# A change to a kernel

A Trainium2 kernel in Tile. Each change is traced through the code before it is run; then its result is given, and at the end why.

## The inputs

From the reference program:

~~~python
D_MODEL = 1024
BATCH = 1
SEQ = 2048
DEPTH = 2
N_MEM = 256
N_MIXERS = 2
N_A = (DEPTH + 1) // 2
N_B = DEPTH // 2
MIX_WIDTH = D_MODEL
MEM_HEADS = 4
MEM_HEAD_DIM = MIX_WIDTH // 4 // MEM_HEADS
MEM_WIDTH = MEM_HEADS * MEM_HEAD_DIM
MIXER_WIDTH = MIX_WIDTH - MEM_WIDTH
GLA_HEADS = 4
GLA_DV = MIXER_WIDTH // GLA_HEADS
GLA_DK = GLA_DV // 2
GLA_HK = GLA_HEADS * GLA_DK
GLA_GATE_RANK = 16
GLA_GATE_TAU = 16.0
GLA_CHUNK = 64
GLA_IN = 2 * GLA_HK + MIXER_WIDTH + GLA_GATE_RANK + MEM_WIDTH + MIX_WIDTH
DIL_GROUPS = ((128, 1), (512, 4), (2048, 16))
DIL_HEADS = 6
DIL_HEAD_DIM = MIXER_WIDTH // DIL_HEADS
DIL_IN = len(DIL_GROUPS) * 3 * MIXER_WIDTH + MEM_WIDTH + MIX_WIDTH
ROPE_THETA = 500000.0
ROPE_DIM = DIL_HEAD_DIM // 4
NORM_EPS = 1e-6
kernel_name = "hybrid_gla_dilated_memxattn"
_drawn_inputs = setup_inputs
def setup_inputs(seed: int = 0) -> dict:
    key = jax.random.key(seed)
    ks = jax.random.split(key, 16)
    f32 = jnp.float32
    nrm = lambda k, shape, scale: jax.random.normal(k, shape, f32) * scale
    return {
        "x": nrm(ks[0], (BATCH, SEQ, D_MODEL), 1.0),
        "mem": nrm(ks[1], (BATCH, N_MEM, D_MODEL), 1.0),
        "mem_norm_w": 1.0 + nrm(ks[2], (D_MODEL,), 0.02),
        "norm_w": 1.0 + nrm(ks[3], (DEPTH, D_MODEL), 0.02),
        "w_memkv": nrm(ks[4], (DEPTH, D_MODEL, 2 * MEM_WIDTH), D_MODEL ** -0.5),
        "w_out": nrm(ks[5], (DEPTH, MIX_WIDTH, D_MODEL), MIX_WIDTH ** -0.5),
        "w_in_a": nrm(ks[6], (N_A, D_MODEL, GLA_IN), D_MODEL ** -0.5),
        "w_gate_up": nrm(ks[7], (N_A, GLA_GATE_RANK, GLA_HK), GLA_GATE_RANK ** -0.5),
        "b_gate": nrm(ks[8], (N_A, GLA_HK), 0.1),
        "gla_norm_w": 1.0 + nrm(ks[9], (N_A, GLA_DV), 0.02),
        "w_in_b": nrm(ks[10], (N_B, D_MODEL, DIL_IN), D_MODEL ** -0.5),
        "final_norm_w": 1.0 + nrm(ks[11], (D_MODEL,), 0.02),
    }
def setup_inputs(seed=0):
    import zlib
    import numpy as np
    out = dict(_drawn_inputs(seed))
    spreads = {}
    factors = {'mem_norm_w': 8.0,
     'norm_w': 3.057,
     'b_gate': 2.872,
     'gla_norm_w': 5.984,
     'final_norm_w': 2.829}
    for name, (base, spread) in spreads.items():
        noise = np.random.default_rng([zlib.crc32(name.encode()), seed]).standard_normal(out[name].shape)
        drawn = base * np.exp(spread * noise) if base else spread * noise
        out[name] = __import__('jax').numpy.asarray(drawn.astype(out[name].dtype))
    for name, factor in factors.items():
        out[name] = (out[name] * factor).astype(out[name].dtype)
    return out
~~~

## The kernel

This version passes the check below. Parts that the changes do not touch are left out, as marked.

~~~python
import math
from contextlib import ExitStack
import concourse.bass as bass
import concourse.tile as tile
from concourse import mybir
F32 = mybir.dt.float32
F32R = mybir.dt.float32r
F16 = mybir.dt.float16
BF16 = mybir.dt.bfloat16
I32 = mybir.dt.int32
AF = mybir.ActivationFunctionType
ALU = mybir.AluOpType
AX = mybir.AxisListType
P = 128
T = 2048
D = 1024
KT = 8
NB = 16
EPS = 1e-6
HA = 4
DK = 96
# ... lines 22 to 28 left out
MANUAL = ("PE", "DVE", "Activation", "Pool")
SUMS_AT = (6, 8, 10, 12, 13, 14)
SWAP = [(i + 16) % 32 for i in range(32)]
def trunk(ctx, tc, a, out):
    nc = tc.nc
    PE, V, A, G, SY = nc.tensor, nc.vector, nc.scalar, nc.gpsimd, nc.sync
    uid = [0]
    def tl(pool, shape, dt, tag):
        uid[0] += 1
        return pool.tile(shape, dt, name=f"{tag}_{uid[0]}", tag=tag)
    def pool(name, bufs=1, side="left", space=None):
        kw = {"space": space} if space is not None else {"side": side}
        return tc.tile_pool(name=name, bufs=bufs, **kw)
    PS = bass.MemoryType.PSUM
    ps_mm = ctx.enter_context(pool("ps_mm", 2, space=PS))
    ps_tr = ctx.enter_context(pool("ps_tr", 2, space=PS))
    ps_g = ctx.enter_context(pool("ps_g", 2, space=PS))
    ps_o = ctx.enter_context(pool("ps_o", 1, space=PS))
    ps_x = ctx.enter_context(pool("ps_x", 1, space=PS))
    dram = ctx.enter_context(pool("dram", 1, space=bass.MemoryType.DRAM))
    cp = ctx.enter_context(pool("const", 1))
    sp = ctx.enter_context(pool("small", 4))
    stg = ctx.enter_context(pool("stg", 1))
    def bank(p_):
        return tl(p_, [P, 512], F32, p_.name)
# ... lines 54 to 58 left out
    ident = cload("ident", [P, P])
    id16 = tl(cp, [P, P], F16, "id16")
    V.tensor_copy(id16, ident)
    ones = tl(cp, [P, P], BF16, "ones")
# ... lines 63 to 65 left out
    def col(n=1):
        ncol[0] += n
        return cols[:, ncol[0] - n:ncol[0]]
    eps = col()
    G.memset(eps, EPS)
    tiny = col()
    G.memset(tiny, 2.0 ** -40)
    lscale = col()
# ... lines 74 to 76 left out
    def bcast_row(ap, n):
        return bass.AP(tensor=ap.tensor, offset=ap.offset, ap=[[0, P], [1, n]])
    def pow2(dst_s, dst_inv, src, lo, target):
        e = tl(sp, [P, 1], F32, "p2e")
        V.tensor_scalar(out=e, in0=src, scalar1=lo, scalar2=None, op0=ALU.max)
        V.tensor_scalar(out=e.bitcast(I32), in0=e.bitcast(I32), scalar1=0x7F800000,
                        scalar2=None, op0=ALU.bitwise_and)
        V.tensor_scalar(out=dst_inv, in0=e, scalar1=1.0 / target, scalar2=None, op0=ALU.mult)
        V.reciprocal(dst_s, dst_inv)
# ... lines 86 to 89 left out
    def norm_scale(raw, junk, cps, dve_sq=False):
        rm = tl(sp, [P, 2], F32, "rm")
# ... lines 92 to 98 left out
        rb = tl(sp, [P, 1], BF16, "rb")
        V.tensor_tensor(out=rb, in0=rm[:, 0:1], in1=rm[:, 1:2], op=ALU.add)
        tot = bank(cps)[:, 0:1]
        PE.matmul(tot, ones, rb, start=True, stop=True)
        s = tl(sp, [P, 1], F32, "ws")
        A.activation(out=s, in_=tot, func=AF.Ln, bias=tiny)
        A.activation(out=s, in_=s, func=AF.Exp, scale=-0.5, bias=lscale)
        V.tensor_scalar(out=s.bitcast(I32), in0=s.bitcast(I32), scalar1=0x7F800000, scalar2=None,
                        op0=ALU.bitwise_and)
        inv = col()
        V.reciprocal(inv, s)
        return s, inv
    def load_w(wt, srcs, n, invh, staging, tag, cps, dve_sq=False):
        raw = tl(staging, [P, KT, n], F32, tag)
        for c0, ap in srcs:
            m = ap.shape[1]
            v = ap.rearrange("(k p) n -> p k n", p=P)
            for k0 in (0, 4):
                SY.dma_start(raw[:, k0:k0 + 4, c0:c0 + m], v[:, k0:k0 + 4, :])
        s, inv = norm_scale(raw, [wt[:, 1, 4 * i:4 * i + 4, :].bitcast(BF16) for i in range(2)], cps, dve_sq)
        for i in range(2):
            ks = slice(4 * i, 4 * i + 4)
            A.activation(out=wt[:, 0, ks], in_=raw[:, ks], func=AF.Copy, scale=s)
            V.scalar_tensor_tensor(out=wt[:, 1, ks], in0=raw[:, ks], scalar=s, in1=wt[:, 0, ks],
                                   op0=ALU.mult, op1=ALU.subtract)
        if invh is not None:
            V.tensor_tensor(out=inv, in0=inv, in1=invh, op=ALU.mult)
        return inv
    def load_w256(ap, invh, wpool, spool=None, cps=None):
        wt = tl(wpool, [P, 2, KT, 256], F16, "w")
# ... lines 129 to 131 left out
        A.activation(out=t, in_=ss, func=AF.Ln, scale=1.0 / dim, bias=eps)
        A.activation(out=t, in_=t, func=AF.Exp, scale=-0.5)
# ... lines 134 to 137 left out
        A.activation(out=j, in_=x, func=AF.Square, accum_out=ss)
        return ss
    def split_T(src, n, emit):
        for k0 in range(0, n, 4):
            k1 = min(k0 + 4, n)
            t = bank(ps_tr)
            for k in range(k0, k1):
                PE.transpose(t[:, (k - k0) * P:(k - k0 + 1) * P], src[:, k * P:(k + 1) * P], ident)
            emit(k0, k1, t[:, :(k1 - k0) * P])
    def split_P(src, n, hl, pt):
        fl = hl.rearrange("p a n -> p (a n)")
        hi, lo = fl[:, :n], fl[:, n:2 * n]
        A.activation(out=hi, in_=src, func=AF.Copy)
# ... lines 151 to 155 left out
        PE.matmul(o, sh, mh, start=first, stop=False)
        PE.matmul(o, sh, ml, start=False, stop=False)
        PE.matmul(o, sl, mh, start=False, stop=last)
# ... lines 159 to 162 left out
    def mem_kv(i, memT, spools):
# ... lines 164 to 169 left out
        for j, w in ((0, wk), (1, wv)):
# ... lines 171 to 176 left out
            rm = tl(sp, [P, 1], BF16, "rb")
            V.tensor_reduce(out=rm, in_=t, axis=AX.X, op=ALU.max, apply_absolute_value=True)
            tot = colsum(rm)
# ... lines 180 to 199 left out
        V.tensor_scalar(out=sc, in0=iq, scalar1=invs[0], scalar2=0.125 / SQ, op0=ALU.mult, op1=ALU.mult)
# ... lines 201 to 206 left out
        A.activation(out=q2[:, :, 0, :], in_=tv, func=AF.Copy, scale=SQ)
        V.scalar_tensor_tensor(out=q2[:, :, 1, :], in0=tv, scalar=SQ, in1=q2[:, :, 0, :], op0=ALU.mult,
                               op1=ALU.subtract)
# ... lines 210 to 240 left out
    def mem_pv(mem, sd, om, po):
# ... lines 242 to 245 left out
        for hh in range(2):
            pth, ptl = ps[hh]
            for jj in range(2):
                j = hh * 2 + jj
                for m in range(2):
                    ts = slice((jj * 2 + m) * P, (jj * 2 + m + 1) * P)
# ... lines 252 to 256 left out
        V.reciprocal(den, den)
        V.tensor_scalar(out=den, in0=den, scalar1=ov, scalar2=None, op0=ALU.mult)
        A.activation(out=om, in_=o[:, 256:512], func=AF.Copy)
        V.tensor_tensor(out=om, in0=o[:, 0:256], in1=om, op=ALU.add)
        omv = om.rearrange("p (h d) -> p h d", h=4)
        V.tensor_tensor(out=omv, in0=omv, in1=den.unsqueeze(2).to_broadcast([P, 4, 64]), op=ALU.mult)
    def silu(ps, n, inv, neg, dst, wk, etag="e"):
        e = tl(wk, [P, 512], F32, etag)
        for c0 in range(0, n, 512 if len(inv) == 1 else 256):
            j = c0 // 256
            w = min(n, 512) if len(inv) == 1 else 256
            V.tensor_scalar(out=e[:, c0:c0 + w], in0=ps[:, c0:c0 + w], scalar1=neg[j], scalar2=87.0,
                            op0=ALU.mult, op1=ALU.min)
        A.activation(out=e[:, :n], in_=e[:, :n], func=AF.Exp)
        A.activation(out=e[:, :n], in_=e[:, :n], func=AF.Ln, bias=one1)
        A.activation(out=e[:, :n], in_=e[:, :n], func=AF.Exp, scale=-1.0)
        for c0 in range(0, n, 512 if len(inv) == 1 else 256):
            j = c0 // 256
            w = min(n, 512) if len(inv) == 1 else 256
            V.scalar_tensor_tensor(out=dst[:, c0:c0 + w], in0=ps[:, c0:c0 + w], scalar=inv[j],
                                   in1=e[:, c0:c0 + w], op0=ALU.mult, op1=ALU.mult)
    def neg_of(inv):
        t = col()
        V.tensor_scalar(out=t, in0=inv, scalar1=-1.0, scalar2=None, op0=ALU.mult)
        return t
    x, w_in_a, w_in_b = a["x"], a["w_in_a"], a["w_in_b"]
    hT_d = [tl(dram, [P, 2, KT, P], F16, f"hTd{b}") for b in range(NB)]
    og_d = [tl(dram, [P, 768], F32, f"ogd{b}") for b in range(NB)]
    x1_d = tl(dram, [T, D], F32, "x1d")
    o_d = [[tl(dram, [P, T], F32, f"od{h}_{g}") for g in range(3)] for h in range(6)]
    st_d = [tl(dram, [2, 3, T], F32, f"std{h}") for h in range(6)]
    f_d = [tl(dram, [4, 3, 512], F32, f"fd{h}") for h in range(6)]
    kv_d = tl(dram, [2, 4, P, 512], F16, "kvd")
    a21_d = tl(dram, [P, 2, 4, T // 2], F16, "a21d")
    s_d = {n: tl(dram, [P, 8, 2, 4, P], F16, n + "d") for n in ("S1", "S2", "S3", "S4")}
    v_d = {(hp, g, i): tl(dram, [P, 4, 2, 4, P], F16, f"vd{hp}_{g}_{i}") for hp in range(3) for g in range(3)
           for i in range(2)}
    sg_d = {h: tl(dram, [P, T], F32, f"sgd{h}") for h in range(8)}
    qm_d = [tl(dram, [P, 4, 512], F16, f"qmd{c}") for c in range(4)]
    br_d = [tl(dram, [P, 4, KT, P], F32, f"brd{c}") for c in range(4)]
    pa_ctx = ctx.enter_context(ExitStack())
    wp = pa_ctx.enter_context(pool("wpa", 5))
    ca = pa_ctx.enter_context(pool("ca", 1))
    sga = pa_ctx.enter_context(pool("sga", 1))
    cn = pa_ctx.enter_context(pool("cn", 1))
    def norm_w_scaled(i, p_, apply=True):
        nwb = tl(p_, [P, D], F32, f"nwb{i}")
        SY.dma_start(nwb, bcast_row(a["norm_w"][i], D))
        m = tl(sp, [P, 1], F32, "rm")
        V.tensor_reduce(out=m, in_=nwb, axis=AX.X, op=ALU.max, apply_absolute_value=True)
        s = tl(sp, [P, 1], F32, "ws")
        inv = col()
        pow2(s, inv, m, 2.0 ** -20, 2.0 ** 9)
        if not apply:
            s0 = col()
            V.tensor_copy(s0, s)
            return nwb, inv, s0
        V.tensor_scalar(out=nwb, in0=nwb, scalar1=s, scalar2=None, op0=ALU.mult)
        return nwb, inv
    with ExitStack() as c1:
        k1 = c1.enter_context(pool("k1", 2, "right"))
        k2 = c1.enter_context(pool("k2", 1, "right"))
        k0 = c1.enter_context(pool("k0", 1, "right"))
        w1 = c1.enter_context(pool("w1", 1, "right"))
        s1 = c1.enter_context(pool("s1", 1, "right"))
        def load_x(b):
# ... lines 323 to 351 stand in the diff
                xts[b + 1] = load_x(b + 1)
            hl = tl(k2, [P, 2, D], F16, "hl")
            ss = tl(sp, [P, 1], F32, "ss")
            A.activation(out=hl[:, 1].bitcast(BF16), in_=xt, func=AF.Square, accum_out=ss)
            yield
            r = rstd_of(ss, 1, D)
            V.scalar_tensor_tensor(out=xt, in0=xt, scalar=r, in1=nw0, op0=ALU.mult, op1=ALU.mult)
            yield
            A.activation(out=hl[:, 0], in_=xt, func=AF.Copy, scale=sh0)
            yield
            V.scalar_tensor_tensor(out=hl[:, 1], in0=xt, scalar=sh0, in1=hl[:, 0], op0=ALU.mult, op1=ALU.subtract)
            hT = tl(k1, [P, 2, KT, P], F16, "hT")
# ... lines 364 to 381 stand in the diff
            SY.dma_start(wraw[r0:r0 + 16, :], a["w_gate_up"])
            if r0 != 32:
                SY.dma_start(wraw[r0 + 16:r0 + 17, :], a["b_gate"])
# ... lines 385 to 395 stand in the diff
            G.memset(t.bitcast(F32), 0.0)
            G.memset(t[:, 16:17].bitcast(F32), 1.0)
            G.memset(t[:, 80:81].bitcast(F32), 1.0)
            gls.append(t)
        tr2 = tl(k0, [P, 2, P], F32, "tr2")
# ... lines 401 to 407 stand in the diff
        cmask = tl(k2, [P, P], I32, "cmask")
        SY.dma_start(cmask, a["cmask"])
        ATs = []
        for i in range(2):
            t = tl(k2, [P, 512], F32, f"AT{i}")
            G.memset(t, 0.0)
# ... lines 414 to 429 stand in the diff
            glT = d["glT"] = tl(k2, [96, P], F32R, "glT")
            V.tensor_copy(glT, t[:96, :P])
        def pre_v(d, j):
            if j == 0:
                d["p1"] = bank(ps_mm)
            o = d["p1"][:, j * 256:(j + 1) * 256]
            proj(o, d["hT"], (wv0, wv1)[j], 0, 256)
# ... lines 437 to 443 stand in the diff
            la = d["la"] = tl(k2, [P, 384], F32, "la")
            A.activation(out=la, in_=z[:, :384], func=AF.Abs)
            A.activation(out=la, in_=la, func=AF.Exp, scale=-1.0)
            A.activation(out=la, in_=la, func=AF.Ln, bias=one1)
            V.scalar_tensor_tensor(out=la, in0=z[:, :384], scalar=0.0, in1=la, op0=ALU.min,
                                   op1=ALU.subtract)
        def pre_la(d):
            d["lah"] = tl(k2, [P, 384], F32R, "lah")
            d["lal"] = tl(k2, [P, 384], F32R, "lal")
            A.activation(out=d["lah"], in_=d["la"], func=AF.Copy)
            V.tensor_tensor(out=d["lal"], in0=d["la"], in1=d["lah"].bitcast(F32), op=ALU.subtract)
        def pre_eb(d):
            bb = bank(ps_g)
            PE.matmul(bb[:, :384], tri, d["lah"], start=True, stop=False)
            PE.matmul(bb[:, :384], tri, d["lal"], start=False, stop=True)
            for nm, sg_ in (("enb", -1.0), ("eb", 1.0)):
                d[nm] = tl(k1, [P, 384], F32, nm)
                A.activation(out=d[nm], in_=bb[:, :384], func=AF.Exp, scale=sg_)
        def pre_elb(d):
            br = bank(ps_g)
            PE.matmul(br[:, :384], rev, d["lah"], start=True, stop=False)
            PE.matmul(br[:, :384], rev, d["lal"], start=False, stop=True)
            for h in range(HA):
                PE.matmul(br[:DK, 384 + 2 * h:386 + 2 * h], d["la"][:, h * DK:(h + 1) * DK], ind, start=True,
                          stop=True)
            d["elb"] = tl(k1, [P, 384], F32, "elb")
            d["dec"] = tl(k1, [DK, 8], F32, "dec")
            A.activation(out=d["elb"], in_=br[:, :384], func=AF.Exp)
            A.activation(out=d["dec"], in_=br[:DK, 384:392], func=AF.Exp)
        def scaled(dst, ps, inv):
            V.scalar_tensor_tensor(out=dst, in0=ps, scalar=inv, in1=dst, op0=ALU.mult, op1=ALU.mult)
        def pre_k(d):
# ... lines 476 to 490 stand in the diff
            scaled(d["eb"][:, 0:256], d["p3"][:, 0:256], iqs[:, 0:1])
        def heads(t):
            return t.rearrange("p (h n) -> p h n", h=HA)
        def gla_T(d):
            d0 = d["dec"].rearrange("p (h c) -> p h c", c=2)[:, :, 0:1].to_broadcast([DK, HA, P])
            t = bank(ps_tr)
            for h in range(HA):
                PE.transpose(t[:DK, h * P:(h + 1) * P], d["enb"][:, h * DK:(h + 1) * DK], ident)
            kT = d["kT"] = tl(k1, [DK, 512], F32, "kT")
            A.activation(out=kT, in_=t[:DK, :], func=AF.Copy)
            t = bank(ps_tr)
            for h in range(HA):
                PE.transpose(t[:DK, h * P:(h + 1) * P], d["eb"][:, h * DK:(h + 1) * DK], ident)
            qT = d["qT"] = tl(k1, [DK, 512], F32, "qT")
            A.activation(out=qT, in_=t[:DK, :], func=AF.Copy)
            qs = d["qs"] = tl(k1, [DK, 512], F32, "qs")
            V.tensor_tensor(out=heads(qs), in0=heads(t[:DK, :]), in1=d0, op=ALU.mult)
        def gla_A(d):
            am = bank(ps_g)
            for h in range(HA):
                hs_ = slice(h * P, (h + 1) * P)
                PE.matmul(am[:, hs_], d["kT"][:, hs_], d["qT"][:, hs_], start=True, stop=True)
            AT = d["AT"] = ATs[d["b"] % 2]
            V.copy_predicated(heads(AT), cmask.unsqueeze(1).to_broadcast([P, HA, P]), heads(am))
        def gla_o(d, S):
            v, elb, dec, AT, qs = (d[k] for k in ("v", "elb", "dec", "AT", "qs"))
            ob = d["ob"] = [bank(ps_o), bank(ps_x)]
            for h in range(HA):
                o = ob[h // 2][:, (h % 2) * DV:(h % 2 + 1) * DV]
                PE.matmul(o, AT[:, h * P:(h + 1) * P], v[:, h * DV:(h + 1) * DV], start=True, stop=False)
                PE.matmul(o, qs[:, h * P:(h + 1) * P], S[:, h, :], start=False, stop=True)
            Sn = tl(k1, [DK, HA, DV], F32, "S")
            for hp in range(2):
                t = bank(ps_g)
                for h in (2 * hp, 2 * hp + 1):
                    PE.matmul(t[:DK, (h % 2) * DV:(h % 2 + 1) * DV], elb[:, h * DK:(h + 1) * DK],
                              v[:, h * DV:(h + 1) * DV], start=True, stop=True)
                for h in (2 * hp, 2 * hp + 1):
                    V.scalar_tensor_tensor(out=Sn[:, h, :], in0=S[:, h, :], scalar=dec[:, 2 * h + 1:2 * h + 2],
                                           in1=t[:DK, (h % 2) * DV:(h % 2 + 1) * DV], op0=ALU.mult, op1=ALU.add)
            d["ss"] = tl(sp, [P, 4], F32, "ss4")
            oj = tl(k2, [P, DV], BF16, "oj")
            for h in range(HA):
                A.activation(out=oj, in_=ob[h // 2][:, (h % 2) * DV:(h % 2 + 1) * DV], func=AF.Square,
                             accum_out=d["ss"][:, h:h + 1])
            return Sn
        def gla_out(d):
            r4 = rstd_of(d["ss"], 4, DV)
            og = tl(k1, [P, 768], F32, "og")
            for h in range(HA):
                V.scalar_tensor_tensor(out=og[:, h * DV:(h + 1) * DV],
                                       in0=d["ob"][h // 2][:, (h % 2) * DV:(h % 2 + 1) * DV],
                                       scalar=r4[:, h:h + 1], in1=gnw, op0=ALU.mult, op1=ALU.mult)
            SY.dma_start(og_d[d["b"]], og)
        def mem_rows():
            mnw = tl(wp, [P, D], F32, "w")
            SY.dma_start(mnw, bcast_row(a["mem_norm_w"], D))
            mts = tl(sga, [P, 2, D], F32, "stg")
            for m in range(2):
                SY.dma_start(mts[:, m, :], a["mem"][m * P:(m + 1) * P, :])
            yield
            rs = []
            for m in range(2):
                ss = tl(sp, [P, 1], F32, "ss")
                A.activation(out=memT[:, 0:2].bitcast(BF16), in_=mts[:, m, :], func=AF.Square, accum_out=ss)
                yield
                rs.append(rstd_of(ss, 1, D))
            for m in range(2):
# ... lines 559 to 561 left out
                for k0_ in (0, 4):
# ... lines 563 to 565 left out
                    V.tensor_copy(memT[:, k0_:k0_ + 4, m * P:(m + 1) * P], t.rearrange("p (k n) -> p k n", n=P))
                    yield
        def mem_load(i):
            ws_ = []
            for j, sp_ in enumerate((stg, sga)):
                w = tl(sp_, [P, KT, 256], F32, "stg")
                SY.dma_start(w, a["w_memkv"][i, :, j * 256:(j + 1) * 256].rearrange("(k p) n -> p k n", p=P))
                ws_.append(w)
            return ws_
        def mem_steps(i, ws_, kv):
            invs = kvi[i]
            for j, w in enumerate(ws_):
                t = bank(ps_mm)
                for m in range(2):
                    for k in range(KT):
                        ms = slice(m * P, (m + 1) * P)
                        PE.matmul(t[:, m * 256:(m + 1) * 256], w[:, k, ms] if j == 0 else memT[:, k, ms],
                                  memT[:, k, :] if j == 0 else w[:, k, :], start=k == 0, stop=k == KT - 1)
                rm = tl(sp, [P, 1], BF16, "rb")
                V.tensor_reduce(out=rm, in_=t, axis=AX.X, op=ALU.max, apply_absolute_value=True)
                yield
                tot = colsum(rm)
                s = tl(sp, [P, 1], F32, "ws")
                inv = col()
                pow2(s, inv, tot, 2.0 ** -40, 2.0 ** 13)
                invs.append(inv)
                A.activation(out=kv[:, 2 * j, :], in_=t, func=AF.Copy, scale=s)
                V.scalar_tensor_tensor(out=kv[:, 2 * j + 1, :], in0=t, scalar=s, in1=kv[:, 2 * j, :],
                                       op0=ALU.mult, op1=ALU.subtract)
                yield
            SY.dma_start(kv_d[i].rearrange("j p n -> p j n"), kv)
        def w2_load(x):
            c0 = 1552 if x == 0 else 1808 + (x - 1) * 256
            raw = tl((stg, sga)[x % 2], [P, KT, 256], F32, "stg")
            v = w_in_a[:, c0:c0 + 256].rearrange("(k p) n -> p k n", p=P)
            for k0_ in (0, 4):
                SY.dma_start(raw[:, k0_:k0_ + 4, :], v[:, k0_:k0_ + 4, :])
            return raw
        def w2_steps(raw):
            wt = tl(wp, [P, 2, KT, 256], F16, "w")
            rm = tl(sp, [P, 2], F32, "rm")
            for i in range(2):
                ks = slice(4 * i, 4 * i + 4)
                A.activation(out=wt[:, 1, ks].bitcast(BF16), in_=raw[:, ks], func=AF.Square,
                             accum_out=rm[:, i:i + 1])
                yield
            rb = tl(sp, [P, 1], BF16, "rb")
            V.tensor_tensor(out=rb, in0=rm[:, 0:1], in1=rm[:, 1:2], op=ALU.add)
            yield
            tot = colsum(rb)
            s = tl(sp, [P, 1], F32, "ws")
            A.activation(out=s, in_=tot, func=AF.Ln, bias=tiny)
            A.activation(out=s, in_=s, func=AF.Exp, scale=-0.5, bias=lscale)
            V.tensor_scalar(out=s.bitcast(I32), in0=s.bitcast(I32), scalar1=0x7F800000, scalar2=None,
                            op0=ALU.bitwise_and)
            inv = col()
            V.reciprocal(inv, s)
            V.tensor_tensor(out=inv, in0=inv, in1=invh0, op=ALU.mult)
            yield
            for i in range(2):
                ks = slice(4 * i, 4 * i + 4)
                A.activation(out=wt[:, 0, ks], in_=raw[:, ks], func=AF.Copy, scale=s)
                yield
                V.scalar_tensor_tensor(out=wt[:, 1, ks], in0=raw[:, ks], scalar=s, in1=wt[:, 0, ks],
                                       op0=ALU.mult, op1=ALU.subtract)
            w2.append((wt, inv))
        blk = [dict(b=b) for b in range(NB)]
# ... lines 633 to 658 stand in the diff
        xts[2] = load_x(2)
        for _ in ga_steps(2):
            pass
        memT = tl(s1, [P, KT, NMEM], F32, "stg")
        kvi = [[], []]
        act = []
        def tick(k=1):
            for _ in range(k):
                if act:
                    if next(act[0], 0) is not None:
                        act.pop(0)
        c1.enter_context(tc.manual_schedule(engines={getattr(mybir.EngineType, e_) for e_ in MANUAL}))
        kvr = w2r = None
        for b in range(NB):
            n = blk_hT(b + 2) if b + 2 < NB else None
            m = blk[b + 1] if b + 1 < NB else None
            if b + 3 < NB:
                act.insert(0, ga_steps(b + 3))
            if b == 0:
                act.append(mem_rows())
            if b in (2, 11):
                kvr = mem_load(b // 11)
            if b == 3:
                kvs = mem_steps(0, kvr, tl(wp, [P, 4, 512], F16, "w"))
            if w2r is not None:
                act.append(w2_steps(w2r))
            w2r = w2_load(b - 5) if 5 <= b < 10 else None
            S = gla_o(blk[b], S)
            if b in (4, 5, NB - 1):
                next(kvs)
            if n:
                pre_gl(n)
            gla_out(blk[b])
            if n:
                pre_v(n, 0)
                pre_glT(n)
                tick(2)
                pre_v(n, 1)
                pre_z(n)
                pre_v_out(n)
            else:
                if b == NB - 2:
                    kvs = mem_steps(1, kvr, tl(k1, [P, 4, 512], F16, "x"))
                next(kvs)
# ... lines 703 to 705 left out
            if n:
                pre_la(n)
# ... lines 708 to 711 left out
            if n:
                pre_qk(n)
                tick(2)
                pre_eb(n)
                pre_k_out(n, "enb")
                pre_q(n)
                tick(2)
                pre_elb(n)
                pre_k_out(n, "elb")
                pre_qk_out(n)
                pre_q_out(n)
            if b in (3, 4):
                next(kvs)
# ... lines 725 to 733 left out
    with ExitStack() as c2:
        wo_p = c2.enter_context(pool("wo", 1, "right"))
        k1 = c2.enter_context(pool("a2k1", 2, "right"))
# ... lines 737 to 741 left out
        V.tensor_scalar(out=bmix, in0=bmix, scalar1=14.0, scalar2=None, op0=ALU.mult)
        bv = tl(sp, [P, 1], F32, "rm")
        V.tensor_scalar(out=bv, in0=kvi[0][1], scalar1=2.0 ** 14, scalar2=None, op0=ALU.mult)
        V.tensor_tensor(out=bmix, in0=bv, in1=bmix, op=ALU.max)
        mhs = ((stg, "stg"), (sga, "stg"))
        def a2_q(b):
            hT = tl(k1, [P, 2, KT, P], F16, "hT")
# ... lines 749 to 770 left out
        def a2_branch(b, om, sg, st):
# ... lines 772 to 784 left out
            def emit(k0, k1_, t):
                hi = bT[:, 0, k0:k1_, :].rearrange("p k n -> p (k n)")
                A.activation(out=hi, in_=t, func=AF.Copy)
                V.tensor_tensor(out=bT[:, 1, k0:k1_, :].rearrange("p k n -> p (k n)"), in0=t, in1=hi,
                                op=ALU.subtract)
            split_T(sg, KT, emit)
            return bT
        def a2_out(b, bT, it):
            cj = tl(sp, [P, 4], F32, "cj")
            V.tensor_scalar(out=cj, in0=iwo, scalar1=it, scalar2=None, op0=ALU.mult)
            xt = tl(k1, [P, D], F32, "x")
# ... lines 796 to 806 left out
        def a2_h2(b, xt):
# ... lines 808 to 817 left out
            def emit(k0, k1_, t):
                tv = t.rearrange("p (k n) -> p k n", n=P)
                hi = h2T[:, 0, k0:k1_, b * P:(b + 1) * P]
                A.activation(out=hi, in_=tv, func=AF.Copy)
                V.tensor_tensor(out=h2T[:, 1, k0:k1_, b * P:(b + 1) * P], in0=tv, in1=hi, op=ALU.subtract)
# ... lines 823 to 854 left out
        hT, om = a2_q(0)
        for j in range(4):
            wt = tl(wo_p, [P, 2, KT, 256], F16, f"wo{j}")
# ... lines 858 to 866 left out
        xt = None
        for b in range(NB):
            bT = a2_branch(b, om, gt[0], gt[1])
            it = gt[2]
            if b + 1 < NB:
                hT, om = a2_q(b + 1)
# ... lines 873 to 878 left out
            xt = xo
# ... lines 880 to 896 left out
    wp = c3.enter_context(pool("wpb", 6))
# ... lines 898 to 908 left out
        for k0 in (0, 4):
            SY.dma_start(d["raw"][:, k0:k0 + 4, j * P:(j + 1) * P], v[:, k0:k0 + 4, :])
    def pair_sq(d):
        d["w"] = [tl(wp, [P, 2, KT, P], F16, "w") for _ in range(d["m"])]
        d["rm"] = tl(sp, [P, 2], F32, "rm")
        for j in range(d["m"]):
            A.activation(out=d["w"][j][:, 1].bitcast(BF16), in_=d["raw"][:, :, j * P:(j + 1) * P], func=AF.Square,
                         accum_out=d["rm"][:, j:j + 1])
    def pair_sum(d, cps, common=False):
        n = d["n"] = 1 if common else d["m"]
        rb = tl(sp, [P, n], BF16, f"rb{n}")
        if common:
            V.tensor_tensor(out=rb, in0=d["rm"][:, 0:1], in1=d["rm"][:, 1:2], op=ALU.add)
        else:
            V.tensor_copy(rb, d["rm"][:, 0:n])
        tot = bank(cps)[:, 0:n]
        PE.matmul(tot, ones, rb, start=True, stop=True)
        d["sc"] = tl(sp, [P, n], F32, f"ws{n}")
        A.activation(out=d["sc"], in_=tot, func=AF.Ln, bias=tiny)
        A.activation(out=d["sc"], in_=d["sc"], func=AF.Exp, scale=-0.5, bias=lscale)
    def pair_scale(d):
        n, m, s = d["n"], d["m"], d["sc"]
        V.tensor_scalar(out=s.bitcast(I32), in0=s.bitcast(I32), scalar1=0x7F800000, scalar2=None,
                        op0=ALU.bitwise_and)
        inv = col(n)
        V.reciprocal(inv, s)
        V.tensor_scalar(out=inv, in0=inv, scalar1=invh1, scalar2=None, op0=ALU.mult)
# ... lines 936 to 942 left out
        A.activation(out=d["w"][j][:, 0], in_=d["raw"][:, :, j * P:(j + 1) * P], func=AF.Copy, scale=d["s"][j])
    def pair_lo(d, j):
        w = d["w"][j]
        V.scalar_tensor_tensor(out=w[:, 1], in0=d["raw"][:, :, j * P:(j + 1) * P], scalar=d["s"][j], in1=w[:, 0],
                               op0=ALU.mult, op1=ALU.subtract)
# ... lines 948 to 963 left out
    with ExitStack() as cv:
        cv.enter_context(tc.manual_schedule(engines={mybir.EngineType.PE}))
# ... lines 966 to 1004 left out
        COMBOS = ("B11", "T2", "T1", "T3", "B21", "T4", "B22")
        def set_raw(c0):
            raw = tl(stg, [P, KT, 256], F32, "stg")
# ... lines 1008 to 1016 left out
            V.tensor_tensor(out=d["inv"], in0=d["inv"], in1=invh1, op=ALU.mult)
# ... lines 1018 to 1031 left out
        def sblock(w, cc, sc, side, done):
            ops = {"A11": (0, 0), "A12": (0, 1), "A22": (1, 1), "S3": (1, 0)}
            def product(i, an):
                o = mm_bank()
                wt = w[COMBOS[i]]
# ... lines 1037 to 1069 left out
        def out_v(u, h, c, t):
            g = u[1]
            vh = tl(vv_, [P, 2, 512], F16, "vh")
            hi, lo = fold(vh[:, 0], g), fold(vh[:, 1], g)
# ... lines 1074 to 1137 left out
            V.scalar_tensor_tensor(out=sg, in0=t, scalar=wg4["inv"][0], in1=e, op0=ALU.mult, op1=ALU.mult)
# ... lines 1139 to 1178 left out
        after = None
        for n, (kind, key, c0) in enumerate(sets):
            if kind == "v":
                fsc[key] = col()
                V.tensor_scalar(out=fsc[key], in0=cur["inv"], scalar1=1.0 / SQ, scalar2=None, op0=ALU.mult)
# ... lines 1184 to 1228 left out
    c4.enter_context(tc.manual_schedule(engines={mybir.EngineType.PE}))
# ... lines 1230 to 1248 left out
    def evac(t, j, c, g, dst, X):
        r0 = 64 * (c // 2) + 32 * j
        A.activation(out=X[r0:r0 + 32, :], in_=t[0:32, :], func=AF.Copy)
        hi = gdst(dst[:, 0, :], g, c)
        A.activation(out=hi, in_=perm(t, g), func=AF.Copy, scale=SQ)
        V.scalar_tensor_tensor(out=gdst(dst[:, 1, :], g, c), in0=perm(t, g), scalar=SQ, in1=hi, op0=ALU.mult,
                               op1=ALU.subtract)
# ... lines 1256 to 1260 left out
        V.tensor_tensor(out=X, in0=X, in1=rope[0][:, cs], op=ALU.mult)
        return W
    def rope_b(g, X, W):
        V.tensor_tensor(out=W, in0=X, in1=W, op=ALU.add)
        A.activation(out=fold(X.bitcast(F16)[:, 0:512], g), in_=perm(W, g), func=AF.Copy, scale=SQ)
    def rope_c(c, g, dsts, X, W):
        hl = X.bitcast(F16).rearrange("p (a n) -> p a n", a=2)
        hi, lo = fold(hl[:, 0], g), fold(hl[:, 1], g)
        V.scalar_tensor_tensor(out=lo, in0=perm(W, g), scalar=SQ, in1=hi, op0=ALU.mult, op1=ALU.subtract)
# ... lines 1270 to 1274 left out
    def att_scores(hd, step, mid=None):
# ... lines 1276 to 1288 left out
        ws = []
        at = 0
        slots = []
        for jj, j in enumerate(js):
# ... lines 1293 to 1296 left out
            ks = slice((j + 1 - w) * P, (j + 1) * P)
# ... lines 1298 to 1300 left out
        at = 0
# ... lines 1302 to 1306 left out
        V.tensor_scalar(out=st[:, jc:jc + 2], in0=mx, scalar1=nsc, scalar2=LSP, op0=ALU.mult, op1=ALU.add)
        if mid:
            mid()
        at = 0
        for jj, j in enumerate(js):
            p_ = pm[:, at:at + ws[jj] * P]
            at += ws[jj] * P
            A.activation(out=p_, in_=p_, func=AF.Exp, scale=sc, bias=st[:, jc + jj:jc + jj + 1],
                         accum_out=st[:, ns + jc + jj:ns + jc + jj + 1])
# ... lines 1316 to 1370 left out
    def prep_load(h, c=None):
        n = P if c is None else 32
        l0 = 0 if c is None else 32 * c
        nm = tl(gk, [16, 3, P], F32, "nm")[:, :, 0:n]
# ... lines 1375 to 1378 left out
    def prep_mix(d):
        h, c, n, nm, dn = d
        mn = tl(gk, [16, P], F32, "mn")[:, 0:n]
        V.tensor_tensor(out=mn, in0=nm[:, 0, :], in1=nm[:, 1, :], op=ALU.min)
        V.tensor_tensor(out=mn, in0=mn, in1=nm[:, 2, :], op=ALU.min)
        for g in range(3):
            V.tensor_tensor(out=nm[:, g, :], in0=mn, in1=nm[:, g, :], op=ALU.subtract)
        A.activation(out=nm, in_=nm, func=AF.Exp)
        return h, c, n, nm, dn, mn
    def prep_out(h, c, n, nm, dn, mn):
        V.tensor_tensor(out=dn, in0=dn, in1=nm, op=ALU.mult)
        V.tensor_tensor(out=mn, in0=dn[:, 0, :], in1=dn[:, 1, :], op=ALU.add)
        V.tensor_tensor(out=mn, in0=mn, in1=dn[:, 2, :], op=ALU.add)
# ... lines 1392 to 1422 left out
        V.tensor_tensor(out=fb[:, 0], in0=o0.rearrange("p (l q) -> p q l", q=16),
                        in1=fb[:, 0], op=ALU.mult)
# ... lines 1425 to 1431 left out
        V.tensor_tensor(out=acc, in0=acc, in1=fb[:, 2], op=ALU.add)
        V.tensor_tensor(out=acc, in0=acc, in1=fb[:, 1], op=ALU.add)
        sv = sg.rearrange("p (l q) -> p q l", q=16)
        V.tensor_tensor(out=sv, in0=acc, in1=sv, op=ALU.mult)
# ... lines 1436 to 1489 left out
    with ExitStack() as c5:
        c5.enter_context(tc.manual_schedule(engines={getattr(mybir.EngineType, e_) for e_ in MANUAL}))
        chunk = None
        for s in range(NS):
            n, e = divmod(s, 8)
            def mid():
                if chunk:
                    evac(*chunk)
# ... lines 1498 to 1579 left out
    xts = []
# ... lines 1581 to 1590 left out
    def w_split(x, j, kh):
        ks = slice(4 * kh, 4 * kh + 4)
# ... lines 1593 to 1616 left out
    def load_x(p_):
        fs.setdefault(p_, dict(p=p_, t={})).update(x=xts[p_ % 4], ss=tl(sp, [P, 4], F32, "ss4"), n=0, e=tl(pk, [P, D], BF16, "pm"))
        SY.dma_start(fs[p_]["x"], x1v[p_])
# ... lines 1620 to 1641 left out
    def f_fin(d, parts):
# ... lines 1643 to 1645 left out
        ts = slice(d["p"] % 4 * P, (d["p"] % 4 + 1) * P)
# ... lines 1647 to 1651 left out
        A.activation(out=d["e"][:, cs], in_=d["x"][:, cs], func=AF.Square,
                     accum_out=d["ss"][:, d["n"]:d["n"] + 1])
        d["n"] += 1
    def f_end(d, w=D):
        tot = tl(sp, [P, 1], F32, "ss")
        V.tensor_reduce(out=tot, in_=d["ss"][:, :d["n"]], axis=AX.X, op=ALU.add)
        r = rstd_of(tot, 1, D)
        xt = d["x"]
# ... lines 1660 to 1822 left out
~~~

## The check

Each version is built for the chip and then run in the instruction-level simulator with its race detector on. The run must end, and the outputs must be finite and agree with the reference within bounds. A version can fail by a data race, a semaphore race, a deadlock, NaN or inf, wrong values, a read of memory that it has not written, or a refusal by the build. The simulator fills memory that was never written with NaN and refuses most reads of bytes that still belong to an earlier tile. Tile gives a tile its slot at its first write; tiles of one tag take their slots in the order in which the code first writes them, while other ready work may be reordered; a deadlock over slots is found when the kernel is built.

## Change 1, to the kernel above

~~~diff
--- before.py
+++ after.py
@@ -323,29 +323,85 @@
             xt = tl(k1, [P, D], F32, "x")
             SY.dma_start(xt, x[b * P:(b + 1) * P, :])
             return xt
-        def lw1(c0, n, spool, tag="stg"):
-            wt = tl(w1, [P, 2, KT, n], F16, f"w1_{c0}")
-            return wt, load_w(wt, [(0, w_in_a[:, c0:c0 + n])], n, invh0, spool, tag, ps_x, c0 != 1280)
-        xts = {0: load_x(0)}
-        nw0, invh0, sh0 = norm_w_scaled(0, k0, False)
-        def ga(b):
+        def ga_head(b, mid=None):
             xt = xts.pop(b)
-            if b > 0 and b + 1 < NB:
-                xts[b + 1] = load_x(b + 1)
             hl = tl(k2, [P, 2, D], F16, "hl")
             ss = tl(sp, [P, 1], F32, "ss")
             A.activation(out=hl[:, 1].bitcast(BF16), in_=xt, func=AF.Square, accum_out=ss)
             r = rstd_of(ss, 1, D)
+            if mid:
+                mid()
             V.scalar_tensor_tensor(out=xt, in0=xt, scalar=r, in1=nw0, op0=ALU.mult, op1=ALU.mult)
+            yield
             hT = tl(k1, [P, 2, KT, P], F16, "hT")
-            def emit(k0, k1_, t):
-                hi = hT[:, 0, k0:k1_, :].rearrange("p k n -> p (k n)")
-                A.activation(out=hi, in_=t, func=AF.Copy, scale=sh0)
-                V.scalar_tensor_tensor(out=hT[:, 1, k0:k1_, :].rearrange("p k n -> p (k n)"), in0=t,
-                                       scalar=sh0, in1=hi, op0=ALU.mult, op1=ALU.subtract)
-            split_T(xt, KT, emit)
+            ts = []
+            for k0_ in (0, 4):
+                t = bank(ps_tr)
+                for k in range(k0_, k0_ + 4):
+                    PE.transpose(t[:, (k - k0_) * P:(k - k0_ + 1) * P], xt[:, k * P:(k + 1) * P], ident)
+                ts.append(t)
+            his = [hT[:, 0, k0_:k0_ + 4, :].rearrange("p k n -> p (k n)") for k0_ in (0, 4)]
+            los = [hT[:, 1, k0_:k0_ + 4, :].rearrange("p k n -> p (k n)") for k0_ in (0, 4)]
+            A.activation(out=his[0], in_=ts[0], func=AF.Copy, scale=sh0)
+            yield
+            V.scalar_tensor_tensor(out=los[0], in0=ts[0], scalar=sh0, in1=his[0], op0=ALU.mult, op1=ALU.subtract)
+            A.activation(out=his[1], in_=ts[1], func=AF.Copy, scale=sh0)
+            yield
+            V.scalar_tensor_tensor(out=los[1], in0=ts[1], scalar=sh0, in1=his[1], op0=ALU.mult, op1=ALU.subtract)
             SY.dma_start(hT_d[b], hT)
-            return hT
+            hTs[b] = hT
+        def lw1_raw(c0, n, spool, tag="stg"):
+            raw = tl(spool, [P, KT, n], F32, tag)
+            v = w_in_a[:, c0:c0 + n].rearrange("(k p) n -> p k n", p=P)
+            for k0_ in (0, 4):
+                SY.dma_start(raw[:, k0_:k0_ + 4, :], v[:, k0_:k0_ + 4, :])
+            return dict(raw=raw, wt=tl(w1, [P, 2, KT, n], F16, f"w1_{c0}"))
+        def lw1_sq(d):
+            raw, wt = d["raw"], d["wt"]
+            rm = d["rm"] = tl(sp, [P, 2], F32, "rm")
+            A.activation(out=wt[:, 1, 0:4].bitcast(BF16), in_=raw[:, 0:4], func=AF.Square, accum_out=rm[:, 0:1])
+            V.tensor_tensor_reduce(out=wt[:, 1, 4:8].bitcast(BF16), in0=raw[:, 4:8], in1=raw[:, 4:8], scale=1.0,
+                                   scalar=0.0, op0=ALU.mult, op1=ALU.add, accum_out=rm[:, 1:2])
+        def lw1_sum(d):
+            rb = tl(sp, [P, 1], BF16, "rb")
+            V.tensor_tensor(out=rb, in0=d["rm"][:, 0:1], in1=d["rm"][:, 1:2], op=ALU.add)
+            tot = bank(ps_x)[:, 0:1]
+            PE.matmul(tot, ones, rb, start=True, stop=True)
+            s = d["s"] = tl(sp, [P, 1], F32, "ws")
+            A.activation(out=s, in_=tot, func=AF.Ln, bias=tiny)
+            A.activation(out=s, in_=s, func=AF.Exp, scale=-0.5, bias=lscale)
+        def lw1_scale(d):
+            s = d["s"]
+            V.tensor_scalar(out=s.bitcast(I32), in0=s.bitcast(I32), scalar1=0x7F800000, scalar2=None,
+                            op0=ALU.bitwise_and)
+            d["inv"] = col()
+            V.reciprocal(d["inv"], s)
+            V.tensor_tensor(out=d["inv"], in0=d["inv"], in1=invh0, op=ALU.mult)
+        def lw1_hi(d, i):
+            ks = slice(4 * i, 4 * i + 4)
+            A.activation(out=d["wt"][:, 0, ks], in_=d["raw"][:, ks], func=AF.Copy, scale=d["s"])
+        def lw1_lo(d, i):
+            ks = slice(4 * i, 4 * i + 4)
+            V.scalar_tensor_tensor(out=d["wt"][:, 1, ks], in0=d["raw"][:, ks], scalar=d["s"], in1=d["wt"][:, 0, ks],
+                                   op0=ALU.mult, op1=ALU.subtract)
+        def lw1_steps(d):
+            lw1_sq(d)
+            yield
+            lw1_sum(d)
+            lw1_scale(d)
+            yield
+            for i in range(2):
+                lw1_hi(d, i)
+                lw1_lo(d, i)
+                yield
+        hTs, xts = {}, {0: load_x(0)}
+        nw0 = tl(k0, [P, D], F32, "nwb0")
+        SY.dma_start(nw0, bcast_row(a["norm_w"][0], D))
+        d2 = lw1_raw(1280, 272, s1)
+        xts[1] = load_x(1)
+        nmx = tl(sp, [P, 1], F32, "rm")
+        nws = tl(sp, [P, 1], F32, "ws")
+        invh0, sh0 = col(), col()
         def ga_steps(b):
             xt = xts.pop(b)
             if b + 1 < NB:
@@ -364,18 +420,6 @@
             SY.dma_start_transpose(hT.rearrange("p a k n -> p (a k) n"), hl.rearrange("p a n -> p (a n)"))
             SY.dma_start(hT_d[b], hT)
             hTs[b] = hT
-        wv2, iv2 = lw1(1280, 272, s1)
-        hTs = {0: ga(0)}
-        xts[1] = load_x(1)
-        hTs[1] = ga(1)
-        wv0, iv0 = lw1(768, 256, stg)
-        wv1, iv1 = lw1(1024, 256, sga)
-        wk1, ik1 = lw1(512, 256, wp, "w")
-        wqk, iqk = lw1(256, 256, wp, "w")
-        wq0, iq0 = lw1(0, 256, wp, "w")
-        iqs = col(2)
-        for j, i_ in ((0, iq0), (1, iqk)):
-            V.tensor_scalar(out=iqs[:, j:j + 1], in0=i_, scalar1=DK ** -0.5, scalar2=None, op0=ALU.mult)
         wraw = tl(k0, [96, 384], F32, "wraw")
         G.memset(wraw, 0.0)
         for r0 in (0, 32, 64):
@@ -385,11 +429,14 @@
         gnw = tl(k2, [P, DV], F32, "gnw")
         SY.dma_start(gnw, bcast_row(a["gla_norm_w"][0], DV))
         bmix = col()
-        V.tensor_reduce(out=bmix, in_=gnw, axis=AX.X, op=ALU.max, apply_absolute_value=True)
+        def setup_g():
+            V.tensor_reduce(out=bmix, in_=gnw, axis=AX.X, op=ALU.max, apply_absolute_value=True)
         wgu = tl(k0, [96, 384], F32R, "wgu")
-        A.activation(out=wgu, in_=wraw, func=AF.Copy)
-        V.tensor_tensor(out=wgu[64:96, :], in0=wraw[64:96, :], in1=wgu[64:96, :].bitcast(F32),
-                        op=ALU.subtract)
+        def setup_w():
+            A.activation(out=wgu, in_=wraw, func=AF.Copy)
+            V.tensor_tensor(out=wgu[64:96, :], in0=wraw[64:96, :], in1=wgu[64:96, :].bitcast(F32),
+                            op=ALU.subtract)
+            V.tensor_copy(tr3, tr2)
         gls = []
         for i in range(2):
             t = tl(k0, [P, 96], F32R, f"gl{i}")
@@ -401,7 +448,6 @@
         SY.dma_start(tr2[:, 0], a["tri"])
         SY.dma_start(tr2[:, 1], a["rev"])
         tr3 = tl(k0, [P, 2, P], F32R, "tr3")
-        V.tensor_copy(tr3, tr2)
         tri, rev = tr3[:, 0], tr3[:, 1]
         ind = tl(k0, [P, 2], F32, "ind")
         SY.dma_start(ind, a["ind"])
@@ -414,16 +460,19 @@
             ATs.append(t)
         S = tl(k1, [DK, HA, DV], F32, "S")
         G.memset(S, 0.0)
+        d0, d1 = lw1_raw(768, 256, stg), lw1_raw(1024, 256, sga)
+        dk, dqk, dq = (lw1_raw(c0, 256, wp, "w") for c0 in (512, 256, 0))
+        wv2, wv0, wv1, wk1, wqk, wq0 = (d["wt"] for d in (d2, d0, d1, dk, dqk, dq))
         def pre_gl(d):
             v = d["v"] = tl(k1, [P, 768], F32, "v")
             p0 = bank(ps_mm)
             proj(p0[:, :272], d["hT"], wv2, 0, 272)
             gl = d["gl"] = gls[d["b"] % 2]
-            A.activation(out=gl[:, 0:16], in_=p0[:, 256:272], func=AF.Copy, scale=iv2)
-            V.scalar_tensor_tensor(out=gl[:, 32:48], in0=p0[:, 256:272], scalar=iv2,
+            A.activation(out=gl[:, 0:16], in_=p0[:, 256:272], func=AF.Copy, scale=d2["inv"])
+            V.scalar_tensor_tensor(out=gl[:, 32:48], in0=p0[:, 256:272], scalar=d2["inv"],
                                    in1=gl[:, 0:16].bitcast(F32), op0=ALU.mult, op1=ALU.subtract)
             V.tensor_copy(gl[:, 64:80], gl[:, 0:16].bitcast(F32))
-            A.activation(out=v[:, 512:768], in_=p0[:, :256], func=AF.Copy, scale=iv2)
+            A.activation(out=v[:, 512:768], in_=p0[:, :256], func=AF.Copy, scale=d2["inv"])
         def pre_glT(d):
             t = bank(ps_tr)
             PE.transpose(t[:96, :P], d["gl"].bitcast(F32), ident)
@@ -437,7 +486,7 @@
         def pre_v_out(d):
             for j in range(2):
                 A.activation(out=d["v"][:, j * 256:(j + 1) * 256], in_=d["p1"][:, j * 256:(j + 1) * 256],
-                             func=AF.Copy, scale=(iv0, iv1)[j])
+                             func=AF.Copy, scale=(d0, d1)[j]["inv"])
         def pre_z(d):
             z = bank(ps_g)
             PE.matmul(z[:, :384], d["glT"], wgu, start=True, stop=True)
@@ -476,15 +525,15 @@
             d["p2"] = bank(ps_mm)
             proj(d["p2"][:, 0:256], d["hT"], wk1, 0, 256)
         def pre_k_out(d, nm):
-            scaled(d[nm][:, 128:384], d["p2"][:, 0:256], ik1)
+            scaled(d[nm][:, 128:384], d["p2"][:, 0:256], dk["inv"])
         def pre_qk(d):
             d["p3"] = bank(ps_mm)
             proj(d["p3"][:, 256:512], d["hT"], wqk, 0, 256)
         def pre_qk_out(d):
             p3 = d["p3"]
-            scaled(d["enb"][:, 0:128], p3[:, 384:512], iqk)
+            scaled(d["enb"][:, 0:128], p3[:, 384:512], dqk["inv"])
             scaled(d["eb"][:, 256:384], p3[:, 256:384], iqs[:, 1:2])
-            scaled(d["elb"][:, 0:128], p3[:, 384:512], iqk)
+            scaled(d["elb"][:, 0:128], p3[:, 384:512], dqk["inv"])
         def pre_q(d):
             proj(d["p3"][:, 0:256], d["hT"], wq0, 0, 256)
         def pre_q_out(d):
@@ -633,26 +682,79 @@
         def blk_hT(b):
             blk[b]["hT"] = hTs.pop(b)
             return blk[b]
-        for b in range(2):
-            pre_gl(blk_hT(b))
-            pre_glT(blk[b])
-            pre_z(blk[b])
-            pre_la(blk[b])
-            pre_eb(blk[b])
-            pre_elb(blk[b])
-        for b in range(2):
-            for j in range(2):
-                pre_v(blk[b], j)
-            pre_v_out(blk[b])
+        start = ExitStack()
+        start.enter_context(tc.manual_schedule(engines={getattr(mybir.EngineType, e_) for e_ in MANUAL}))
+        wst = []
+        def wn(k=1):
+            for _ in range(k):
+                if wst:
+                    if next(wst[0], 0) is not None:
+                        wst.pop(0)
+        def nw_max():
+            V.tensor_reduce(out=nmx, in_=nw0, axis=AX.X, op=ALU.max, apply_absolute_value=True)
+        g0, g1 = ga_head(0, nw_max), ga_head(1)
+        next(g0)
+        pow2(nws, invh0, nmx, 2.0 ** -20, 2.0 ** 9)
+        V.tensor_copy(sh0, nws)
+        lw1_sq(d2)
+        next(g0)
+        lw1_sum(d2)
+        next(g0)
+        lw1_scale(d2)
+        lw1_hi(d2, 0)
+        next(g0, 0)
+        lw1_lo(d2, 0)
+        lw1_hi(d2, 1)
+        lw1_lo(d2, 1)
+        next(g1)
+        wst.append(lw1_steps(d0))
+        wn()
+        pre_gl(blk_hT(0))
+        setup_w()
+        next(g1)
+        pre_glT(blk[0])
+        next(g1)
+        next(g1, 0)
+        pre_z(blk[0])
+        wn()
+        pre_gl(blk_hT(1))
+        pre_la(blk[0])
+        wn(2)
+        pre_eb(blk[0])
+        pre_v(blk[0], 0)
+        wst += [lw1_steps(d1), lw1_steps(dk), lw1_steps(dqk), lw1_steps(dq)]
+        wn(2)
+        pre_glT(blk[1])
+        pre_elb(blk[0])
+        pre_z(blk[1])
+        wn(2)
+        pre_v(blk[0], 1)
+        pre_la(blk[1])
+        pre_v_out(blk[0])
+        wn(2)
+        pre_v(blk[1], 0)
+        pre_eb(blk[1])
+        wn(2)
+        pre_v(blk[1], 1)
+        setup_g()
+        pre_v_out(blk[1])
+        wn(2)
+        pre_elb(blk[1])
         for b in range(2):
             pre_k(blk[b])
+            wn(2)
             for nm in ("enb", "elb"):
                 pre_k_out(blk[b], nm)
+        wn(20)
+        iqs = col(2)
+        for j, i_ in ((0, dq["inv"]), (1, dqk["inv"])):
+            V.tensor_scalar(out=iqs[:, j:j + 1], in0=i_, scalar1=DK ** -0.5, scalar2=None, op0=ALU.mult)
         for b in range(2):
             pre_qk(blk[b])
             pre_q(blk[b])
             pre_qk_out(blk[b])
             pre_q_out(blk[b])
+        start.close()
         w2, wo = [], []
         gla_T(blk[0])
         gla_A(blk[0])
~~~

### Trace

1. The diff in order.
   - Hunk 1: `lw1` and `ga` go. `ga_head` comes, a generator with three yields, holding two `ps_tr` banks in `ts`, an `hT` tile and the `hl` junk. `load_w` is split into `lw1_raw/sq/sum/scale/hi/lo/steps`, touching `stg`, `sga`, `wp` tag `w`, the `w1_*` tags and `ps_x`. `nw0`, `nmx`, `nws`, `invh0` and `sh0` are made early.
   - Hunk 2: the eager weight loads and `iqs` leave this place.
   - Hunks 3 and 4: `setup_g` and `setup_w` defer the `bmix`, `wgu` and `tr3` writes.
   - Hunks 5 to 7: raw loads of `d0, d1, dk, dqk, dq`; the scales now come from `d["inv"]`.
   - Hunk 8: a startup under `manual_schedule` on PE, DVE, Activation and Pool interleaves `g0`, `g1`, the weight steps and the `pre_*` calls; `start.close()` ends it.

2. Are the weights written before use? `d2` takes `lw1_sq`, `lw1_sum`, `lw1_scale`, and both `hi`/`lo` halves before `pre_gl(blk_hT(0))`. `d2["inv"]` is set by `d["inv"] = col()` and multiplied by `invh0`, which `pow2(nws, invh0, nmx, ...)` wrote earlier on the same engine. `sh0` is written by `V.tensor_copy(sh0, nws)` before the second `next(g0)` reads it as `scale=sh0`. These names are in order.

3. Does `wn` advance and pop correctly? `lw1_steps` yields None four times (after the square, after the scale, and after each half), then the default 0 pops it. For `d0`: `wn()`, `wn()` and `wn(2)` spend the four yields. The first tick of the next `wn(2)` pops `d0`, and the second squares `d1`. So `wv0` is complete after the fourth tick, which is the `wn(2)` before `pre_v(blk[0], 0)`. That closes for `wv0`.

4. Is `wv1` complete before `pre_v(blk[0], 1)`? After the square of `d1`, the next `wn(2)`, following `pre_z(blk[1])`, does the sum/scale and the first half (`wt[:, :, 0:4]`). `pre_v(blk[0], 1)` then reads all of `wv1`, whose second half is written only by the following `wn(2)`. `proj` is left out, but it takes the whole weight and the products run over `KT` = 8 k-tiles. Recount: the tick list for `d0` is square (first `wn()`), sum/scale (second `wn()`), halves 0 and 1 (`wn(2)` after `pre_la(blk[0])`). Next come `wst +=` and `wn(2)`: pop, then `d1` square. Then `wn(2)`: `d1` sum/scale, `d1` half 0. The generator yields after `lw1_lo(d, 0)`, so half 1 does stand after `pre_v(blk[0], 1)` in program order. `wt[:, 1, 4:8]` then still holds the BF16 squares and `wt[:, 0, 4:8]` has never been written. This is a read of unwritten bytes, if the kernel gets that far.

5. Can the schedule reach that point? The `ps_tr` slots are next. The pool is `pool("ps_tr", 2, space=PS)`, and `bank` gives [128, 512] F32, that is 2048 bytes per partition, one bank. The pools total 2+2+2+1+1 = 8 banks, and the Trainium skill's PSUM page gives 8 banks per partition, so there is no ninth.
   - `g0` takes slot 0 (`ts[0]`) and slot 1 (`ts[1]`).
   - Their readers, `his[0]`, `los[0]`, `his[1]` and `los[1]`, are all issued by `next(g0, 0)`.
   - Both slots can then be freed; no hold remains from `g0`.

6. `g1` on the same tag. The first `next(g1)` stops after the `xt` scaling. The second `next(g1)` writes `ts[0]` and `ts[1]` by eight transposes into slots 0 and 1, issues `A.activation(out=his[0], in_=ts[0], ...)`, and yields. Still to be issued are `los[0]` reading `ts[0]`, `his[1]` reading `ts[1]`, and `los[1]` reading `ts[1]`. At this moment both slots are live.

7. The very next call is `pre_glT(blk[0])`: `t = bank(ps_tr)`, `PE.transpose(t[:96, :P], ...)`, then `V.tensor_copy(glT, t[:96, :P])`. This is the fifth `ps_tr` tile, and its first write needs slot 0 back. Slot 0 is released only after every accessor of `g1`'s `ts[0]`, and one of them is `V.scalar_tensor_tensor(out=los[0], in0=ts[0], ...)`, in the third `next(g1)`, after `pre_glT`. Slot 1 waits on `los[1]`, later still.

8. Can the vector engine run `los[0]` first? The block was entered with `manual_schedule` over `MANUAL = ("PE", "DVE", "Activation", "Pool")`, so the DVE stream is kept in written order: `tensor_copy(glT, t)` precedes `los[0]`. The Trainium skill's TensorE page also says that VectorE's queue is strict FIFO, so a waiting copy is not overtaken. The cycle is:
   - the glT transpose waits for the slot held by `ts[0]`;
   - that slot waits for `los[0]`;
   - `los[0]` stands behind `tensor_copy(glT)` on DVE;
   - the copy waits for the glT transpose.

   Nothing from another engine breaks it: `his[0]` can finish, but it is only one of the two readers.

9. Would the old order have met this? It ran `ga(1)` to its end before any `pre_glT`, so both banks had all their readers ahead of the glT transpose. The interleaving at the second yield is what puts a third `ps_tr` tile between a pair's write and its last read.

10. Remaining places, briefly. `setup_w` writes `wgu` and `tr3` before `pre_z` and `pre_eb`. The gate memsets precede `pre_gl`. `iqs` is written after `wn(20)`: by then at most 16 yields and four pops are left, so all the weights are done. `x` tag: `xts[0]` and `xts[1]` fill two slots, and `load_x(2)` follows their last reads. `setup_g` precedes the use of `bmix` in the later phase. `tensor_tensor_reduce` reads SBUF FP32 and writes SBUF BF16 with an FP32 sum; the Trainium skill does not say more on it.

11. Ranking. The slot cycle of steps 6 to 8 lies in the fixed order of the startup and is met as soon as the instructions are laid out, before the half-written `wv1` of step 4 could be read. The forecast is a deadlock over the two `ps_tr` slots, found while building; the `wv1` read comes second and would show only if DVE were free to hoist `los[0]`.

Verdict before the run: it deadlocks (chance of passing: 3 in 100).

### Result

The version deadlocked.

~~~text
DeadlockException: Deadlock detected!
Tile stg_252_1075 (needed by I-1076, InstDMACopy from kernel.py::599) is waiting for a slot of tag 'stg' of pool 'sga' (bufs=1); all of that tag's slots are held by stg_129_271.
Tile stg_305_1453 (needed by I-1454, InstDMACopy from kernel.py::621) is waiting for a slot of tag 'stg' of pool 'stg' (bufs=1); all of that tag's slots are held by stg_127_267.
Tile ps_tr_157_391 (needed by I-392, InstMatmult from kernel.py::478) is waiting for a slot of tag 'ps_tr' of pool 'ps_tr' (bufs=2); all of that tag's slots are held by ps_tr_155_380, ps_tr_156_385.
Tile hT_219_874 (needed by I-875, InstDmaTransposeAnt from kernel.py::420) is waiting for a slot of tag 'hT' of pool 'k1' (bufs=2); all of that tag's slots are held by hT_142_306, hT_154_379.
Tile x_281_1276 (needed by I-1277, InstDMACopy from kernel.py::324) is waiting for a slot of tag 'x' of pool 'k1' (bufs=2); all of that tag's slots are held by x_215_863, x_235_975.
If the tiles on a line above must be live at the same time, raise bufs= for their tag or give some of them another tag.
  line 1921, in kernel: with tile.TileContext(nc, schedule_with_timeline_sim=True) as tc, ExitStack() as ctx:
~~~

## Trying a fix

Steps 7 and 8 found it: `ps_tr_157_391`, needed by I-392, is the glT bank, and `ps_tr_155_380` and `ps_tr_156_385` are `g1`'s pair. `pre_glT(blk[0])` must follow that pair's last reads. Step 4's unfinished `wv1` also needs one more tick before `pre_v(blk[0], 1)`.

~~~diff
--- before.py
+++ after.py
@@ -713,7 +713,7 @@
         setup_w()
         next(g1)
-        pre_glT(blk[0])
         next(g1)
         next(g1, 0)
+        pre_glT(blk[0])
         pre_z(blk[0])
         wn()
@@ -728,5 +728,5 @@
         pre_elb(blk[0])
         pre_z(blk[1])
-        wn(2)
+        wn(3)
         pre_v(blk[0], 1)
         pre_la(blk[1])
~~~

With both `los` reads issued first, the glT bank can take a freed slot, and `pre_z(blk[0])` still follows its copy. `wn(3)` runs scale, half 0 and half 1 of `d1`. The later ticks then finish `dk` before `pre_k`, and `wn(20)` finishes `dq`. The other PSUM tags and the single `la`, `lah` and `glT` slots recount cleanly in written order. The main risk is a fault in unprinted lines that the deadlock hid. Chance of passing: 87 in 100.

The patched version passed the check.

The pass bears out that the slot cycle is gone. Moving `pre_glT(blk[0])` removes it, since `wn(3)` touches no `ps_tr` tile. No run tested either edit alone, so the pass does not show that `wn(3)` was needed, and its need rests partly on the left-out `proj`. The patch cures the fault for the check, though the patched version was not run on a chip. It gives up starting the glT transpose before `g1`'s last two steps. Calling `pre_glT(blk[0])` before the second `next(g1)` is another place that the code shows; no run tested it.

## Why change 1 failed

The check's text says that a tile takes its slot at its first write. A slot comes back only after the last use of the tile that holds it. Under `manual_schedule` a freeing read on one of the engines it is entered with cannot move ahead of a waiting instruction written before it on that engine. Before the change `ga(1)` ran to its end before any `pre_glT`.

The second fault has its own rule: every half of a weight must be written before the first product that reads it. The old `lw1(1024, 256, sga)` finished `wv1` in one call, ahead of every `pre_v`.

On a chip. The build stops while the instructions are being ordered, so no program exists and nothing reaches a chip.

The trace in hindsight. Steps 6 to 8 decided it, and they hold against the message.

Step 11 is too narrow where it says the `wv1` read "would show only if DVE were free to hoist `los[0]`": moving `pre_glT(blk[0])` alone would also lift the cycle and expose it.

The second fault of step 4 stands in the printed order: half 1 of `d1` is written after `pre_v(blk[0], 1)`. No run showed it by itself, and step 4 rested partly on `proj`, left out. The patched version lacks it, because `wn(3)` reaches half 1 before that call.

To carry over. When a generator under `manual_schedule` yields while tiles, in PSUM or SBUF, still have unissued uses, count the live tiles of that tag against bufs before each interleaved call, and check whether the freeing use stands behind that call's own work on an engine. Count generator ticks, the popping tick included, against each weight's first read.
